# A change to a kernel

A Trainium2 kernel in Tile. Each change is traced through the code before it is run; then its result is given, and at the end why.

## The inputs

From the reference program:

~~~python
D_MODEL = 2048
BATCH = 1
SEQ = 256
DEPTH = 1
HEAD_DIM = 128
N_HEADS_SB = (D_MODEL // HEAD_DIM) // 2
N_HEADS_DSA = (D_MODEL // HEAD_DIM) - N_HEADS_SB
SB_WIDTH = N_HEADS_SB * HEAD_DIM
DSA_WIDTH = N_HEADS_DSA * HEAD_DIM
IDX_HEADS = 16
IDX_DIM = 64
TOPK_MAX = 256
ROPE_THETA = 500000.0
ROPE_FRACTION = 4
D_FF = 5504
CONV_WIDTH = 3
Q_BLOCK = 128
EPS = 1e-6
NEG_BIG = -1e30
COL_SIZES = (
    SB_WIDTH, SB_WIDTH, SB_WIDTH,
    DSA_WIDTH, HEAD_DIM, HEAD_DIM,
    IDX_HEADS * IDX_DIM, IDX_DIM,
    IDX_HEADS,
)
IN_COLS = sum(COL_SIZES)
SPLIT_POINTS = tuple(int(v) for v in np.cumsum(COL_SIZES)[:-1])
_first_inputs = first_inputs
_narrow_inputs = first_inputs
DEPTH_2 = 2
CHUNK = 64
A_HEADS = 6
A_DIM = A_HEADS * HEAD_DIM
B_HEADS = 6
B_Q_LORA = 512
B_KV_LORA = 256
B_NOPE = 128
B_ROPE = 64
B_V = 128
B_DIM = B_HEADS * B_V
ROPE_THETA_2 = 10000.0
C_HEADS = 4
C_QK = 64
C_V = 2 * C_QK
C_DIM = C_HEADS * C_V
REL_BUCKETS = 32
REL_MAX_DIST = 128
def setup_inputs(seed=0):
    out = dict(first_inputs(seed))
    for name, value in second_inputs(seed + 1).items():
        if name != "x":
            out[name + "_2"] = value
    return out
def setup_inputs(seed=0):
    import zlib
    import numpy as np
    out = dict(_drawn_inputs(seed))
    spreads = {}
    factors = {'norm_g_2': 8.0,
     'b_forget_2': 4.833,
     'mla_q_norm_g_2': 8.0,
     'w_uq_2': 4.701,
     'mla_kv_norm_g_2': 8.0,
     'w_ukv_2': 3.452,
     'lambda_q1_2': 8.0,
     'lambda_k1_2': 8.0,
     'lambda_q2_2': 64.0,
     'lambda_k2_2': 64.0,
     'diff_subln_g_2': 8.0,
     'rel_bias_2': 2.907,
     'final_norm_g_2': 8.795}
    for name, (base, spread) in spreads.items():
        noise = np.random.default_rng([zlib.crc32(name.encode()), seed]).standard_normal(out[name].shape)
        drawn = base * np.exp(spread * noise) if base else spread * noise
        out[name] = __import__('jax').numpy.asarray(drawn.astype(out[name].dtype))
    for name, factor in factors.items():
        out[name] = (out[name] * factor).astype(out[name].dtype)
    return out
~~~

## The kernel

This version passes the check below. Parts that the changes do not touch are left out, as marked.

~~~python
import math
from collections import deque
import numpy as np
import concourse.bass as bass
import concourse.tile as tile
from concourse import mybir
from concourse._compat import with_exitstack
F32 = mybir.dt.float32
F32R = mybir.dt.float32r
I32 = mybir.dt.int32
AF = mybir.ActivationFunctionType
ALU = mybir.AluOpType
AX = mybir.AxisListType
D = 2048
T = 256
P = 128
KD = D // P
D_FF = 5504
NFF = D_FF // P
FF_CHUNKS = ((0, 15), (15, 14), (29, 14))
TOPK = 64
NIN1 = 5456
EPS = 1e-6
NEG = -1e30
MARK = -3e38
BIG = 3e38
A_H, B_H, C_H = 6, 6, 4
IN_SIZES = (768, 768, 768, 6, 768, 512, 256, 64, 768, 512, 512, 512, 512)
IN_OFF = [0]
for _n in IN_SIZES:
    IN_OFF.append(IN_OFF[-1] + _n)
(O_AQ, O_AK, O_AV, O_AF, O_AG, O_CQ, O_CKV, O_KR, O_BG, O_DQ, O_DK, O_DV, O_DG, NIN2) = IN_OFF
COLUMNS = (
    ("c", 16), ("norm1_g", 16), ("b_ada", 96), ("sb_norm_g", 8), ("dsa_norm_g", 8), ("norm2_g", 16), ("final_norm_g", 16), ("norm_g_2", 32),
    ("mla_q_norm_g_2", 8), ("mla_kv_norm_g_2", 4), ("diff_subln_g_2", 2), ("final_norm_g_2", 16), ("conv_w0", 86), ("conv_w1", 86), ("conv_w2", 86), ("conv_b", 86),
)
TWO_PI = 2.0 * math.pi
LN_SET = "natural_log_exp_and_others"
CST = {}
LANES = 3
RAW, AHEAD, HIGH_AHEAD = 7, 4, 3
GAP = {"diff": 2, "sb": 1}
ADA_FIFO = 3
ADA_PARTS = (0, 1, 2, 4, 8, 12, 16)
ADA_ENGINES = "TTTPTTPPPTTTTT"
ADA_STEPS = ((0, 6, 8), (6, 17, 16), (17, 31, 16), (31, 46, 16), (46, 88, 60))
# ... lines 47 to 57 stand in the diff
    n = np.abs(rel)
    base = np.where(rel > 0, 16, 0)
    edges = (8, 12, 16, 23, 32, 46, 64, 91)
    large = 7 + sum((n >= e).astype(np.int64) for e in edges)
    return base + np.where(n < 8, n, large)
def _constants():
    cols = []
    def put(name, a):
        full = np.zeros((P, a.shape[1]), np.float32)
        full[: a.shape[0]] = a
        CST[name] = (sum(c.shape[1] for c in cols), a.shape[1])
        cols.append(full)
    i = np.arange(P)
    put("ident", np.eye(P, dtype=np.float32))
    put("ntri", np.where(i[:, None] >= i[None, :], -1.0, 0.0))
    put("st01", (i[:, None] < i[None, :]).astype(np.float32))
    put("stneg", np.where(i[:, None] < i[None, :], 0.0, NEG))
    put("causal", np.concatenate([np.zeros((P, P)), np.where(i[None, :] <= i[:, None], 0.0, NEG)], 1))
    put("chunk", np.concatenate([np.zeros((P, P)), np.where(i[None, :] // 64 <= i[:, None] // 64, 0.0, NEG)], 1))
    def swap(width, rot):
        m = np.zeros((P, P), np.float32)
        for b in range(0, P, width):
            for j in range(rot):
                m[b + (j + rot // 2) % rot, b + j] = 1.0
        return m
    dup = np.concatenate([np.eye(64), np.eye(64)], 1)
    pix, pb = swap(64, 16), swap(64, 64)
    put("perm1", np.concatenate([np.pad(dup, ((0, 64), (0, 0))), np.pad(np.concatenate([pix[:64, :64]] * 2, 1), ((0, 64), (0, 0)))], 1))
    put("perm2", np.concatenate([pb, np.pad(dup, ((0, 64), (0, 0))), np.pad(np.concatenate([pb[:64, :64]] * 2, 1), ((0, 64), (0, 0)))], 1))
    def freq(width, rot, theta):
        half = rot // 2
        f = (np.float64(theta) ** (-np.arange(half) / half)).astype(np.float32)
        col, sign = np.zeros((P, 1), np.float32), np.zeros((P, 1), np.float32)
        for b in range(0, P, width):
            col[b : b + half, 0] = f
            col[b + half : b + rot, 0] = f
            sign[b : b + half, 0] = -1.0
            sign[b + half : b + rot, 0] = 1.0
        return col, sign
    fds, sds = freq(128, 32, 500000.0)
    fix, six = freq(64, 16, 500000.0)
    put("freq", np.concatenate([fds, fix, sds, six], 1))
    fb, sb = freq(64, 64, 10000.0)
    ang = (np.arange(T, dtype=np.float32)[None, :] * fb).astype(np.float32).astype(np.float64)
    put("rope2", np.concatenate([np.cos(ang), np.sin(ang) * sb], 1))
    onehot = np.zeros((32, 384), np.float32)
    rel = np.arange(-255, 128)
    onehot[_t5_bucket(rel), np.arange(383)] = 1.0
    put("onehot", onehot)
    return np.ascontiguousarray(np.concatenate(cols, 1).astype(np.float32))
class Lane:
    def __init__(self, psum, pool, n):
        self.psum, self.pool, self.n = psum, pool, n
    def ps(self, which, shape):
        return self.psum.tile(shape, F32, tag=f"l{self.n}{which}", name=f"l{self.n}{which}")
    def sb(self, tag, shape, dt=F32):
        return self.pool.tile(shape, dt, tag=f"l{self.n}_{tag}", name=f"l{self.n}_{tag}")
class Side:
    def __init__(self, lanes):
        self.lanes = lanes
        self.run = [None] * len(lanes)
        self.wait = deque()
# ... lines 120 to 124 left out
        self.open = {}
    def spawn(self, group, fn, after=()):
        self.open[group] = self.open.get(group, 0) + 1
        if group == "ada":
            self.wait.appendleft((group, fn, after))
        else:
            self.wait.append((group, fn, after))
    def pick(self, n):
        for j, (group, fn, after) in enumerate(self.wait):
            if self.tick >= self.next.get(group, 0) and not any(self.open.get(a, 0) for a in after):
# ... lines 135 to 140 left out
    def resume(self, n):
# ... lines 142 to 145 left out
        except StopIteration:
            self.run[n] = None
            self.open[group] -= 1
# ... lines 149 to 169 left out
    def drain(self, *groups):
        while any(self.open.get(g, 0) for g in groups):
# ... lines 172 to 175 left out
        while any(r is not None for r in self.run) or self.wait:
            self.advance()
            self.late()
class Step:
# ... lines 180 to 195 left out
    def views(self, raw, split):
        at, k0, out = 0, 0, []
        whole = all(n == T for _, n, _ in self.parts)
        for kc, n in [(sum(k for k, _, _ in self.parts), T)] if whole else [(k, n) for k, n, _ in self.parts]:
            out.append((raw[:, at : at + kc * n].rearrange("p (k n) -> p k n", n=n), split[:, k0 : k0 + kc, :n]))
            at, k0 = at + kc * n, k0 + kc
        return out
@with_exitstack
def kernel_body(ctx, tc, I, out, plan):
    nc = tc.nc
    cst = I["constants"]
    PE, ACT, DVE = nc.tensor, nc.scalar, nc.vector
    cp = ctx.enter_context(tc.tile_pool(name="cp", bufs=1))
    sp = ctx.enter_context(tc.tile_pool(name="sp", bufs=1))
    wp = ctx.enter_context(tc.tile_pool(name="wp", bufs=1))
# ... lines 211 to 214 left out
    side = Side([Lane(pp, lp, n) for n in range(LANES)])
    XT = cp.tile([P, KD, T], F32, name="XT")
    def slot(tag, name):
        return sp.tile([P, 2, T], F32, tag=tag if isinstance(tag, str) else f"s{tag}", name=name)
    class Act:
# ... lines 220 to 226 left out
        def H(self, k):
            return self.both(k)[:, 0, :]
        def L(self, k):
            return self.both(k)[:, 1, :]
    def b2(t, n=2):
        return t.unsqueeze(1).broadcast_to([t.shape[0], n, t.shape[1]])
    def ring(name, shape=(P, 2, T)):
        return lp.tile(list(shape), F32, tag="w", bufs=3, name=name)
# ... lines 235 to 254 left out
    def split(dst, src, scale=None):
        h, l = dst
        ACT.activation(h, src, AF.Copy) if scale is None else ACT.activation(h, src, AF.Identity, scale=scale)
        if scale is None:
            DVE.tensor_tensor(l, src, h.bitcast(F32), ALU.subtract)
        else:
            DVE.scalar_tensor_tensor(l, src, scale, h.bitcast(F32), op0=ALU.mult, op1=ALU.subtract)
    def rsqrt(L, dst, ms, n, pre=None, w=T):
# ... lines 263 to 268 left out
        ACT.activation(r, ms, AF.Ln, scale=1.0 / n, bias=EPSC)
        DVE.tensor_scalar(e, ms, -0.5 / n, -0.5 * EPS, op0=ALU.mult, op1=ALU.add)
        ACT.activation(r, r, AF.Exp, scale=-0.5)
        DVE.tensor_tensor(e, e, r, ALU.mult)
        DVE.tensor_tensor(e, e, r, ALU.mult)
        DVE.scalar_tensor_tensor(dst, e, 1.5, r, op0=ALU.add, op1=ALU.mult)
# ... lines 275 to 280 left out
    for j in range(0, KD, 4):
        nc.sync.dma_start(XT[:, j : j + 4, :], I["x"][:, j : j + 4, :])
    posi = sp.tile([P, T], I32, tag="m3l", name="posi")
    nc.gpsimd.dma_start(posi, bass.AP(tensor=I["positions"].tensor, offset=I["positions"].offset, ap=[[0, P], [1, T]]))
    MOD = cp.tile([P, 96], F32, name="MOD")
# ... lines 286 to 306 left out
    BLOCKS = [(f"k{k0}", k0 * P, D + k0 * P, (k1 - k0) * P) for k0, k1 in zip(ADA_PARTS, ADA_PARTS[1:])]
    BLOCKS += [(f"b{b}", 1024 * b, 1024 * b + 512, 512) for b in (4, 5)]
    BLOCKS += [(f"n{k0}", 3 * D + k0 * P, 4 * D + k0 * P, 512) for k0 in range(0, KD, 4)]
# ... lines 310 to 317 left out
    def ada_view(t, o0, o1, n):
        w = o1 - o0
        lo = o0 - o0 % w
        return t[:, lo : lo + 2 * w].rearrange("p (h c) -> p h c", h=2)[:, :, o0 - lo : o0 - lo + n]
# ... lines 322 to 326 left out
    def ada_finish(L, blk, acc):
# ... lines 328 to 337 left out
        dst, bias = (ada_view(t, blk[1] // P, blk[2] // P, 2 * nj).rearrange("p h (a j) -> p h a j", j=nj) for t in (MOD, col("b_ada", 0, 96)))
        src = ps.rearrange("p j (h a r) -> p h a j r", h=2, a=2)[:, :, :, :, 0]
        for h in range(2):
            DVE.tensor_tensor(dst[:, h], src[:, h], bias[:, h], ALU.add)
        yield
        ada_done.add(blk[0])
    def ada_on_pe(L, blk):
        w = blk[3]
        acc = L.ps("a", [P, w // 2])
        for k0 in range(0, KD, 1024 // w):
            while not (len(ada_fifo) > 1 and ada_fifo[1][3] + 1 <= ada["tick"]):
                yield
            for k in range(k0, k0 + 1024 // w, 512 // w):
# ... lines 351 to 355 left out
    def ada_eat(most=9):
        while most and ada_fifo and ada_fifo[0][3] + 1 <= ada["tick"]:
            most -= 1
            (blk, engine), k, raw, _ = ada_fifo[0]
            if engine == "P":
                if ada["busy"] is None and k == 0:
                    ada["busy"] = blk
                    side.spawn("ada", lambda L: ada_on_pe(L, blk))
# ... lines 364 to 368 left out
            if k == (1, nj - 1, 1):
                dst, bias = (ada_view(t, blk[1] // P, blk[2] // P, nj) for t in (MOD, col("b_ada", 0, 96)))
                DVE.tensor_tensor(dst, SUMS[:, :, :nj, 0], bias, ALU.add)
# ... lines 372 to 376 left out
            return wp.tile([P, 1024], F32, tag="raw", bufs=RAW, name="ada")
        tag, n = ("wl", 3) if ada["taken"] < 4 else ("wh", HIGH_AHEAD + 1)
        return wp.tile([P, 1024], F32, tag=tag, bufs=n, name="ada")
# ... lines 380 to 402 left out
    def mod(part, m):
        return MOD[:, part * 16 + m : part * 16 + m + 1]
    steps = []
    def mm_feature(ps, act, ks, n, first, last):
        blocks = [(m, min(P, n - m * P)) for m in range((n + P - 1) // P)]
        def go(wh, wl):
            order = [(j, m) for m in range(len(blocks)) for j in range(len(ks))] if last else [(j, m) for j in range(len(ks)) for m in range(len(blocks))]
            for j, m in order:
# ... lines 411 to 413 left out
                    for x, (a, b) in enumerate(((wh, act.H(k)), (wh, act.L(k)), (wl, act.H(k)))):
                        PE.matmul(o, a[:, j, wsl], b, start=first and j == 0 and m == 0 and x == 0,
                                  stop=last and j == len(ks) - 1 and x == 2, skip_group_check=True)
        return go
    def mm_halves(ps, act, ks, first, last):
        def go(wh, wl):
            order = [(j, m) for m in range(2) for j in range(len(ks))] if last else [(j, m) for j in range(len(ks)) for m in range(2)]
            for j, m in order:
                msl = slice(m * P, (m + 1) * P)
                end = last and j == len(ks) - 1
                PE.matmul(ps[0][m], wh[:, j, msl], act.both(ks[j]), start=first and j == 0, stop=False, skip_group_check=True)
                PE.matmul(ps[0][m][:, 1, :], wl[:, j, msl], act.H(ks[j]), start=False, stop=end, skip_group_check=True)
        return go
    def mm_token(ps, act, ks, n, first, last):
        def go(wh, wl):
            for j, k in enumerate(ks):
                for tt in range(2):
                    tsl = slice(tt * P, (tt + 1) * P)
                    for x, (a, b) in enumerate(((act.H(k), wh), (act.L(k), wh), (act.H(k), wl))):
                        PE.matmul(ps[0][:, tt, :n], a[:, tsl], b[:, j, :n],
                                  start=first and j == 0 and tt == 0 and x == 0,
                                  stop=last and j == len(ks) - 1 and x == 2, skip_group_check=True)
        return go
    def unit(loads, n, ks, act, evac, token=False, pre=None, kc=4, koff=0, pre_at=0, delay=0, halves=None):
        ps = [None]
        pieces = [ks[i : i + kc] for i in range(0, len(ks), kc)]
        for i, pk in enumerate(pieces):
            first, last = i == 0, i == len(pieces) - 1
            parts = [(len(pk), n, [(o, w, name, row + (pk[0] - koff) * P, c) for o, w, name, row, c in loads])]
            if halves:
                core = mm_halves(ps, act, pk, first, last)
            elif token:
                core = mm_token(ps, act, pk, n, first, last)
            else:
                core = mm_feature(ps, act, pk, n, first, last)
# ... lines 449 to 454 left out
            steps.append(Step(parts, mm, (lambda: evac(ps[0])) if last else None, pre if i == pre_at else None, delay))
    def mat(name, c0, n, row=0):
        return [(0, n, name, row, c0)]
    G = {}
    HALF = (Act("m", 0, 4), Act("a", 0, 0))
    MIX, H2 = Act("m"), Act("a")
# ... lines 461 to 468 left out
    def start_x():
        ps = side.lanes[-1].ps("b", [P, T])
        ada["tick"] += 1
        for j in range(4):
            x = [XT[:, 4 * j + 2 * h : 4 * j + 2 * h + 2, :] for h in range(2)]
            sq, more = ring("sq"), slot(f"a{5 + j % 2}h", "more")
# ... lines 475 to 481 left out
    def keep_busy(L, which, n, rhs=None):
        ps = L.ps(which, [P, T])
        for _ in range(n):
            PE.matmul(ps, ones, XT[:, 0, :] if rhs is None else rhs, start=True, stop=True)
    def ms_ps(L, acc, which="b"):
# ... lines 487 to 491 left out
    def rope_tables():
# ... lines 493 to 498 left out
        DVE.tensor_scalar(g, g, magic, None, op0=ALU.subtract)
# ... lines 500 to 509 left out
        for j in range(2):
            ACT.activation(COS1[:, j, :], g[:, j, :], AF.Sin, bias=HALFPI, scale=-1.0)
# ... lines 512 to 516 left out
    def h_tile(act, k, RS, a, sh, pool=False):
        t = ring("ht", (P, T))
        if pool:
            nc.gpsimd.tensor_tensor(t, XT[:, k, :], RS, ALU.mult)
            nc.gpsimd.tensor_scalar(t, t, a[:, k : k + 1], None, op0=ALU.mult)
        else:
            DVE.scalar_tensor_tensor(t, XT[:, k, :], a[:, k : k + 1], RS, op0=ALU.mult, op1=ALU.mult)
        b = mod(sh, k)
        ACT.activation(act.H(k), t, AF.Identity, bias=b)
        DVE.scalar_tensor_tensor(act.L(k), t, b, act.H(k).bitcast(F32), op0=ALU.add, op1=ALU.subtract)
    def acol(dst, lo, n, part, gname):
        DVE.scalar_tensor_tensor(dst[:, lo : lo + n], MOD[:, part * 16 + lo : part * 16 + lo + n], 1.0, col(gname, lo, n), op0=ALU.add, op1=ALU.mult)
# ... lines 529 to 543 left out
    def first_tile(k):
        x = xn[:, k, :]
        v = ring("hv", (P, T))
        a, b = a1[:, k : k + 1], mod(0, k)
        ACT.activation(HALF[0].H(k), x, AF.Identity, bias=b, scale=a)
        DVE.tensor_scalar(v, x, a, b, op0=ALU.mult, op1=ALU.add)
        DVE.tensor_tensor(HALF[0].L(k), v, HALF[0].H(k).bitcast(F32), ALU.subtract)
# ... lines 551 to 556 left out
    def rope_tile(L, s, perm, R, cos, sin, nt=2):
# ... lines 558 to 566 left out
        DVE.tensor_tensor(t[:R, :nt], src, b2(sin[:R], nt), ALU.mult)
        DVE.tensor_tensor(s[:R, :nt], s[:R, :nt], b2(cos[:R], nt), ALU.mult)
# ... lines 569 to 600 left out
    def indexer(L, qt):
# ... lines 602 to 604 left out
        for g in range(4):
            ps = [L.ps("ab"[j], [P, 2, T]) for j in range(2)]
            for m in range(2):
                for j in range(2):
                    po = 64 * j
                    PE.matmul(ps[j][:, m, :n], S[f"qix{g}"][po : po + 64, m, tsl], kix[po : po + 64, :n], start=True, stop=True)
# ... lines 611 to 635 left out
    def softmax(L, z, Pt, masks, scale, tag=""):
        mx = L.sb("mx" + tag, [P, 2])
        sm = L.sb("sm" + tag, [P, 2])
        for qt, (a, b) in enumerate(QS):
            DVE.tensor_tensor_reduce(Pt[:, a:b], z[:, a:b], masks[qt], -scale, BIG, ALU.add, ALU.min, mx[:, qt : qt + 1])
        for qt, (a, b) in enumerate(QS):
            ACT.activation(Pt[:, a:b], Pt[:, a:b], AF.Exp, bias=mx[:, qt : qt + 1], scale=-1.0, accum_out=sm[:, qt : qt + 1])
# ... lines 643 to 663 left out
    def merge(L, o, idx, g, acc, first):
        mix_pair(idx // 2)
        ACT.activation(MIX.H(idx), o, AF.Identity, scale=g)
        DVE.scalar_tensor_tensor(MIX.L(idx), o, g, MIX.H(idx).bitcast(F32), op0=ALU.mult, op1=ALU.subtract)
# ... lines 668 to 684 left out
    def dsa_head(L, h):
        z = L.ps("a", [P, 384])
        s = S[f"qds{h // 2}"]
        scores(z, [(s[:, h % 2, :], S["kvds"][:, 0, :])])
        yield True
        Pt = L.sb("t3", [P, 384])
        sel = selm.rearrange("p a b -> p (a b)")
        rc = softmax(L, z, Pt, (sel[:, 0:P], sel[:, P:]), P**-0.5)
        for qt, (a, b) in enumerate(QS):
            DVE.tensor_scalar(Pt[:, a:b], Pt[:, a:b], rc[:, qt : qt + 1], None, op0=ALU.mult)
        yield
        yield
        o = yield from pv(L, Pt, lambda tt: vds[:, tt, :])
        if done["d"] == 0:
            free.extend([f"m{j}{x}" for j in range(4) for x in "hl"])
        merge(L, o, 8 + h, col("dsa_norm_g", h), sqd, done["d"] == 0)
        done["d"] += 1
        done[h] = 1
        if done.get(h ^ 1):
            free.append(f"s{1 + h // 2}")
    def sb_head(L, h):
        z = L.ps("a", [P, 384])
        q, k = S[f"qsb{h // 2}"][:, h % 2, :], S[f"ksb{h // 2}"][:, h % 2, :]
        v = S[f"vsb{h // 2}"]
        hs = slice((h % 2) * P, (h % 2 + 1) * P)
        PE.matmul(z[:, 0:T], k[:, 0:P], q, start=True, stop=False, skip_group_check=True)
        PE.matmul(z[:, T:384], k[:, P:T], q[:, P:T], start=False, stop=False, skip_group_check=True)
        for a in (0, T):
            PE.matmul(z[:, a : a + P], ident, STNEG, start=False, stop=False, skip_group_check=True)
        yield True
        e = L.sb("t1", [P, 384])
        s = L.sb("t3", [P, 384])
        ACT.activation(e, z, AF.Abs)
        ACT.activation(e, e, AF.Exp, scale=-1.0)
        ACT.activation(e, e, AF.Ln, bias=ONE)
        DVE.scalar_tensor_tensor(s, z, 0.0, e, op0=ALU.max, op1=ALU.add)
        yield
        yield
        PE.matmul(z[:, 0:T], NTRI, s[:, 0:T], start=False, stop=False, skip_group_check=True)
        PE.matmul(z[:, P:T], NONE_, s[:, T:384], start=False, stop=False, skip_group_check=True)
        PE.matmul(z[:, T:384], NTRI, s[:, T:384], start=False, stop=True, skip_group_check=True)
        yield True
        w = L.sb("t2", [P, 384])
        ACT.activation(w, z, AF.Exp)
        yield
        o = L.ps("b", [P, T])
        PE.matmul(o, v[:, 0, hs], w[:, 0:T], start=True, stop=False, skip_group_check=True)
        PE.matmul(o[:, P:T], v[:, 1, hs], w[:, T:384], start=False, stop=True, skip_group_check=True)
        yield True
        merge(L, o, h, col("sb_norm_g", h), sqs, done["s"] == 0)
        done["s"] += 1
        done[8 + h] = 1
        if done.get(8 + (h ^ 1)):
            free.extend([f"s{5 + h // 2}", f"a{h // 2}l", f"a{h // 2}h"])
    def in_evac(name, i, first, last, how, scale=None, then=None):
        R = 80 if name == "small" else P
        nt = 1 if name == "small" else 2
        def ev(ps):
            if first:
                S[name] = slot(i, name)
            s = S[name][:R, :nt]
            f = scale if last and scale is not None else 1.0
            if how == "add":
                DVE.tensor_tensor(s, ps[:R, :nt], s, ALU.add)
            else:
                ACT.activation(s, ps[:R, :nt], AF.Copy, scale=f)
            if last and then:
                then()
        return ev
    def rope_now(name, perm, R, cos, sin, nt=2):
        def go():
            s, t = S[name][:R, :nt], ring("rot")[:R, :nt]
            DVE.stream_shuffle(t, s, perm)
            DVE.tensor_tensor(t, t, b2(sin[:R], nt), ALU.mult)
            DVE.tensor_tensor(s, s, b2(cos[:R], nt), ALU.mult)
            DVE.tensor_tensor(s, s, t, ALU.add)
        return go
    def h_part(L, lo, n):
        acol(a1, lo, n, 1, "norm1_g")
        yield
# ... lines 765 to 776 stand in the diff
        side.spawn("rds", vds_tok)
    def both(*fs):
        def go():
            for f in fs:
                f()
        return go
    class Whole:
        both = staticmethod(lambda k: HALF[k // 8].both(k))
        H = staticmethod(lambda k: HALF[k // 8].H(k))
        L = staticmethod(lambda k: HALF[k // 8].L(k))
    units = []
    def u(*args, **kw):
        units.append((args, kw))
    u("small", 5376, 80, "m0l", then=lambda: side.spawn("rix", small1))
    for j in range(4):
        then = rope_now(f"qix{j}", SIX, 96, COSI, SINI)
        u(f"qix{j}", 4352 + 256 * j, 256, f"m{j}h", then=both(then, after_qix) if j == 3 else then)
    u("kvds", 4096, 256, 0, then=kvds_job)
    for j in range(4):
        then = rope_now(f"qds{j}", SDS, 32, COSD, SIND)
        u(f"qds{j}", 3072 + 256 * j, 256, 1 + j, then=both(then, after_qds) if j == 3 else then)
    for j in range(4):
        u(f"ksb{j}", 1024 + 256 * j, 256, f"a{j}l")
        u(f"qsb{j}", 256 * j, 256, 5 + j, scale=P**-0.5)
        def heads(j=j):
            for h in (2 * j, 2 * j + 1):
                side.spawn("sb", lambda L, h=h: sb_head(L, h), after=("rix", "rds", "idx"))
            if j == 3:
                side.spawn("rss", lambda L: rs_o(L, sqs, RSs), after=("sb",))
        u(f"vsb{j}", 2048 + 256 * j, 256, f"a{j}h", then=heads, token=True)
    hstart = {}
    BANK_ALL = [("mm", 2), ("mm", 2)] + [(f"l{n}{x}", 1) for n in range(LANES) for x in "ab"]
    open_at = []
    def in_unit(n, k0, k1, how, bank, held, kc=4):
        (name, c0, w, i), kw = units[n][0], dict(units[n][1])
        first, last = k0 == 0, k1 == KD
        nt = (w + P - 1) // P
        R = min(w, P)
        token = kw.pop("token", False)
        end = n not in held if k0 == 0 else True
        ps = held.get(n) or [None]
        ev = in_evac(name, i, first or n in held, last, how, **kw)
        out = []
        def prep():
            ps[0] = pp.tile([P, 2, T], F32, tag=bank[0], bufs=bank[1], name=bank[0])
            if how == "put":
                ACT.copy(ps[0][:R], S[name][:R] if nt == 2 else b2(S[name][:R, 0, :]))
        for k in range(k0, k1, kc):
            ks = list(range(k, min(k + kc, k1)))
            start, stop = k == k0 and (k0 == 0 or how == "add"), k + kc >= k1 and end
            core = (mm_token if token else mm_feature)(ps, Whole, ks, w, start, stop)
            extra = None
            if w < P and stop:
                def extra(wh, k=ks[0]):
                    PE.matmul(ps[0][:R, 1, :], wh[:, 0, :R], Whole.H(k), start=False, stop=True, skip_group_check=True)
            def mm(wh, wl, core=core, extra=extra):
                core(wh, wl)
                if extra:
                    extra(wh)
            st = Step([(len(ks), w, [(0, w, W_IN, ks[0] * P, c0)])], mm, (lambda: ev(ps[0])) if stop else None,
                      prep=prep if k == k0 and bank else None)
            out.append(st)
        return out
    held, turn, at = {}, 0, 0
    for lo, hi, k0, k1, how in IN_PASSES:
        fresh = k0 == at and k0 > 1
        at = max(at, k1)
        if fresh:
            hstart[len(steps) - LEAD_IN] = (f"k{k0}",), f"hk{k0}", lambda L, k0=k0, n=k1 - k0: h_part(L, k0, n)
        here, kw = [], k1 - k0
        for n in range(lo, hi):
            if k1 <= 2 and n < 8:
                if k0 == 0:
                    held[n] = [None]
                bank = BANK_ALL[n] if k0 == 0 else None
            elif k1 < 12 and lo < 17:
                bank = (BANK_ALL[:2] + BANK_ALL[4:6])[turn % 4]
                turn += 1
            else:
                bank = BANK_ALL[0]
            here.append(in_unit(n, k0, k1, how, bank, held, kc=min(4, kw)))
        if k0 == 1:
            held.clear()
        if kw < 4:
            g = 4 // kw
            here = [Step.join([x[0] for x in here[j : j + g]], kw) for j in range(0, len(here), g)]
        else:
            here = [st for x in here for st in x]
        if fresh:
            here[0].pre = lambda k0=k0: side.drain(f"hk{k0}")
        if k1 == 12 and lo == 0:
            open_at.append(len(steps) + len(here) + 2)
        steps.extend(here)
    n_in = len(steps)
    sq1 = acc
    a2 = cp.tile([P, KD], F32, name="a2")
    def add_sq(acc, src, u, scale=None):
        sq = ring("sq")
        if scale is None:
            ACT.activation(sq, src, AF.Square)
        else:
            for j in range(2):
                ACT.activation(sq[:, j], src[:, j], AF.Square, scale=scale[j])
        if u == 0:
            nc.gpsimd.tensor_copy(acc, sq)
        else:
            nc.gpsimd.tensor_tensor(acc, acc, sq, ALU.add)
    def wout_evac(u, RS, last):
        def ev(ps):
            t = ring("wo")
            x = XT[:, 2 * u : 2 * u + 2, :]
            late = last and u >= 6
            if late:
                sq = side.lanes[8 - u].sb("t1", [P, 2, T])
                G["lastsq"] = G.get("lastsq", []) + [sq]
            for j in range(2):
                DVE.scalar_tensor_tensor(t[:, j], ps[:, j, :], mod(2, 2 * u + j), RS, op0=ALU.mult, op1=ALU.mult)
                if late:
                    DVE.tensor_tensor(x[:, j], x[:, j], t[:, j], ALU.add)
                    ACT.activation(sq[:, j], x[:, j], AF.Square)
            if not late:
                DVE.tensor_tensor(x, x, t, ALU.add)
                if last:
                    add_sq(sq1, x, u)
                if last and u == 5:
                    ada_until(*norm2_blocks(*FF_PARTS[:2]))
# ... lines 903 to 909 stand in the diff
    def norm2():
        flush()
        side.close(1)
        L = side.lanes[0]
        RS2 = G["RS2"] = cp.tile([P, T], F32, tag="RSa", name="RS2")
        ps = L.ps("b", [P, T])
        for x, q in enumerate([sq1[:, 0], sq1[:, 1]] + [sq[:, j] for sq in G["lastsq"] for j in range(2)]):
            PE.matmul(ps, ones, q, start=x == 0, stop=x == 5)
        keep_busy(L, "a", 5)
        rsqrt(L, RS2, ps, D)
# ... lines 920 to 930 stand in the diff
        side.drain(*groups)
    def h2_rest(L, k0, k1):
        acol(a2, k0, k1 - k0, 4, "norm2_g")
        yield
        for k in range(k0, k1):
            h_tile(H2, k, G["RS2"], a2, 3, pool=k % 2 == 1)
            yield
    W_OUT = ("w_out", 0)
    for half, RS in ((1, RSd), (0, RSs)):
        ks = list(range(8 * half, 8 * half + 8))
        groups = ("dsa", "rsd") if half else ("sb", "rss")
        for u_ in range(8):
            unit(mat(W_OUT, 256 * u_, 256), 256, ks, MIX, wout_evac(u_, RS, half == 0),
                 pre=(lambda g=groups, h=half: wout_start(g, h)) if u_ == 0 else None)
    n_wout = len(steps)
    W_UP, W_DOWN = ("w_up", 0), ("w_down", 0)
    partial = {}
    BANKS = (("mm", "mm"), ("l1a", "l1b"))
    banks = iter(n % 2 for n in range(1000))
    def fold(dst, ps, more=False):
        for m in range(2):
            a = dst[:, m, :]
            if more:
                DVE.tensor_tensor(a, ps[m][:, 0, :], a, ALU.add)
            else:
                ACT.copy(a, ps[m][:, 0, :])
            DVE.tensor_tensor(a, ps[m][:, 1, :], a, ALU.add)
    def part_evac(pair):
        def ev(ps):
            if pair in partial:
                fold(partial[pair], ps, more=True)
            else:
                partial[pair] = slot(f"m{pair // 2 + 1}{'hl'[pair % 2]}" if pair < 14 else 8 + len([x for x in FF_TWICE if 14 <= x < pair]), "part")
                fold(partial[pair], ps)
        return ev
    def up_evac(act, pair, j):
        def ev(ps):
            def gen():
                nonlocal ps
                if pair in partial:
                    part_evac(pair)(ps)
                    ps = partial[pair]
                else:
                    halves, ps = ps, ring("fu")
                    fold(ps, halves)
                y = ring("fy")
                for m in range(2):
                    c = pair + NFF * m
                    ACT.activation(y[:, m], ps[:, m, :], AF.Identity, bias=col("conv_b", c), scale=col("conv_w2", c))
                for m in range(2):
                    c = pair + NFF * m
                    DVE.scalar_tensor_tensor(y[:, m, 1:], ps[:, m, : T - 1], col("conv_w1", c), y[:, m, 1:], op0=ALU.mult, op1=ALU.add)
                    DVE.scalar_tensor_tensor(y[:, m, 2:], ps[:, m, : T - 2], col("conv_w0", c), y[:, m, 2:], op0=ALU.mult, op1=ALU.add)
                yield
                g = y[:, 0]
                ACT.activation(g, g, AF.Silu)
                DVE.tensor_tensor(g, g, y[:, 1], ALU.mult)
                split((act.H(j), act.L(j)), g)
                yield
            g = gen()
            next(g)
            soon.append(lambda: next(g))
# ... lines 993 to 996 left out
    def down_evac(nxt, u, c):
        def ev(ps):
# ... lines 999 to 1003 left out
            if c == 2:
                for j in range(2):
                    m = 2 * u + j
                    DVE.scalar_tensor_tensor(XT[:, m, :], down[u][:, j, :], mod(5, m), XT[:, m, :], op0=ALU.mult, op1=ALU.add)
                ms = [2 * u, 2 * u + 1]
                for m in ms:
                    split((nxt.H(m), nxt.L(m)), XT[:, m, :], scale=fgn[:, m : m + 1])
                x = XT[:, 2 * u : 2 * u + 2, :]
                add_sq(sq1, x, u)
                add_sq(sq2, x, u, scale=[col("final_norm_g", m) for m in ms])
        return ev
    def up_unit(pair, k0, k1, evac, pre=None):
        unit([(0, P, W_UP, 0, pair * P), (P, P, W_UP, 0, D_FF + pair * P)], 256,
             list(range(k0, k1)), H2, evac, pre=pre, halves=BANKS[next(banks)])
    def ff_pass(k0, k1):
        if k0:
            hstart[len(steps) - LEAD_FF] = norm2_blocks(k0, k1), f"h2{k0}", lambda L: h2_rest(L, k0, k1)
        return (lambda: side.drain(f"h2{k0}")) if k0 else norm2
    for k0, k1 in zip(FF_PARTS, FF_PARTS[1:-1]):
        pre = ff_pass(k0, k1)
        for n, pair in enumerate(FF_TWICE):
            up_unit(pair, k0, k1, part_evac(pair), pre=None if n else pre)
            if k0 == 0 and n == 1:
# ... lines 1027 to 1029 left out
                for x in range(1, len(H2_TILES) - 1):
                    steps[n_wout + x].pre = lambda x=x: h2_tiles(*H2_TILES[x : x + 2])
    def opened():
        side.shut = ()
    XA = [Act("a"), Act("a")]
    for c, (f0, nf) in enumerate(FF_CHUNKS):
        GV = Act("m")
        for j in range(nf):
            pair = f0 + j
            up_unit(pair, FF_PARTS[-2] if pair in FF_TWICE else 0, KD, up_evac(GV, pair, j), pre=None if pair else ff_pass(*FF_PARTS[-2:]))
# ... lines 1040 to 1051 left out
    def block2_consts():
        rp = cp.tile([P, 2 * T], F32, tag="k2", name="rope2")
        nc.gpsimd.dma_start(rp, cst[:, CST["rope2"][0] : CST["rope2"][0] + 2 * T])
        G["cosb"], G["sinb"] = rp[:, :T], rp[:, T:]
        pm = cp.tile([P, 4 * P], F32, tag="k3", name="perm2")
        nc.gpsimd.dma_start(pm[:, : 3 * P], cst[:, CST["perm2"][0] : CST["perm2"][0] + 3 * P])
        G["pb"], G["dupi"], G["dupb"] = (pm[:, j * P : (j + 1) * P] for j in range(3))
        G["chunk"] = const("chunk", tag="selm")
# ... lines 1060 to 1065 left out
        G["bf"] = bf
# ... lines 1067 to 1070 left out
        G["oh"], G["rb"], G["lamin"] = oh, rb, lam
    def t5_job(L):
        block2_consts()
        yield
        lam = G["lamin"]
# ... lines 1076 to 1080 left out
        G["lamd"] = d
# ... lines 1082 to 1084 left out
        PE.matmul(ps[:4], G["rb"][:32, :], G["oh"][:32], start=True, stop=True)
# ... lines 1086 to 1100 left out
        DVE.tensor_tensor(t5, t5, b2(G["chunk"], 4), ALU.add)
        G["t5"] = t5
        yield
    def rs_cols(L, RS, dst, hold=0):
# ... lines 1105 to 1112 left out
    def first_rs(L):
# ... lines 1114 to 1123 left out
        RSX = G["rsx"] = cp.tile([P, T], F32, tag="RSa", name="RSX")
        rsqrt(L, r2, ps2, D, pre=q)
        DVE.tensor_tensor(RSX, r1, r2, ALU.mult)
        side.spawn("rsc", lambda L: rs_cols(L, RSX, rsx, 3), after=("rsx",))
        side.spawn("x2", lambda L: second_x(L, r1))
        yield
    def second_x(L, r1):
        for m in range(KD):
            DVE.scalar_tensor_tensor(XT[:, m, :], XT[:, m, :], col("final_norm_g", m), r1, op0=ALU.mult, op1=ALU.mult)
# ... lines 1133 to 1135 left out
        ACT.activation(e, G["lamd"], AF.Exp)
        nl = cp.tile([P, 2], F32, name="lamv")
        gl = cp.tile([P, 2], F32, name="gl")
        for l in range(2):
            li = 0.8 - 0.6 * math.exp(-0.3 * l)
            DVE.scalar_tensor_tensor(nl[:, l : l + 1], e[:, l, 0:1], li, e[:, l, 1:2], op0=ALU.add, op1=ALU.subtract)
            DVE.tensor_scalar(gl[:, l : l + 1], col("diff_subln_g_2", l), 1.0 - li, None, op0=ALU.mult)
        G["lam"], G["gl"] = nl, gl
        yield
    def layer_rs(L):
# ... lines 1146 to 1148 left out
        RSX = G["rsx"]
        rsqrt(L, RSX, ps, D)
        side.spawn("rsc", lambda L: rs_cols(L, RSX, rsx, 3), after=("rsx",))
        yield
    def layer(l):
# ... lines 1154 to 1158 left out
        last = l == 1
# ... lines 1160 to 1162 left out
        def fm_evac(name, i, RS, scale=None, then=None, nt=2, R=P, need=False):
            def ev(ps):
# ... lines 1165 to 1167 left out
                rs = RS() if callable(RS) else RS
                if scale is None:
                    DVE.tensor_tensor(s[:R, :nt], ps[:R, :nt], b2(rs[:R], nt), ALU.mult)
                else:
                    DVE.scalar_tensor_tensor(s[:R, :nt], ps[:R, :nt], scale, b2(rs[:R], nt), op0=ALU.mult, op1=ALU.mult)
# ... lines 1173 to 1175 left out
        def tm_evac(name, i, rcol, then=None):
            def ev(ps):
                side.drain("rsc")
                s = S2[name] = slot(i, name)
                for tt in range(2):
                    ACT.activation(s[:, tt], ps[:, tt, :], AF.Copy, scale=rcol[:, tt : tt + 1])
# ... lines 1182 to 1184 left out
        RSX = lambda: G["rsx"]
        def small2(s):
# ... lines 1187 to 1190 left out
            def kr(L):
                yield from rope_dup(L, S2["krd"], s[:, 0, :], G["dupi"], G["dupb"], G["cosb"], G["sinb"])
            def af(L):
# ... lines 1194 to 1197 left out
                DVE.tensor_scalar(x[r], s[r, 0, :], G["bf"][r, l : l + 1], None, op0=ALU.add)
                ACT.activation(e[r], x[r], AF.Abs)
                ACT.activation(e[r], e[r], AF.Exp, scale=-1.0)
                ACT.activation(e[r], e[r], AF.Ln, bias=ONE[r])
                DVE.scalar_tensor_tensor(e[r], x[r], 0.0, e[r], op0=ALU.min, op1=ALU.subtract)
# ... lines 1203 to 1212 left out
            side.spawn("sm2", kr)
            side.spawn("sm2", af)
# ... lines 1215 to 1217 left out
        def fox(L, h):
# ... lines 1219 to 1225 left out
            M = L.sb("t2", [P, 384])
# ... lines 1227 to 1236 left out
        def mla(L, h):
# ... lines 1238 to 1245 left out
            ch = G["chunk"]
# ... lines 1247 to 1252 left out
        def diff(L, h):
# ... lines 1254 to 1262 left out
            t5 = G["t5"][:, h, :]
# ... lines 1264 to 1268 left out
            DVE.tensor_scalar(r2, r2, G["lam"][:, l : l + 1], None, op0=ALU.mult)
            for qt, (a, b) in enumerate(QS):
                DVE.tensor_scalar(P2[:, a:b], P2[:, a:b], r2[:, qt : qt + 1], None, op0=ALU.mult)
                DVE.scalar_tensor_tensor(P1[:, a:b], P1[:, a:b], r1[:, qt : qt + 1], P2[:, a:b], op0=ALU.mult, op1=ALU.subtract)
# ... lines 1273 to 1276 left out
            ACT.activation(oq, o, AF.Copy)
# ... lines 1278 to 1283 left out
            rs = L.sb("t2", [P, 384])[:, :T]
            rsqrt(L, rs, ps, P)
            DVE.scalar_tensor_tensor(oq, oq, G["gl"][:, l : l + 1], rs, op0=ALU.mult, op1=ALU.mult)
        H, CQ, M = XA[l], Act("m", 0, 5), Act("m")
        R = {}
        unit([(0, 64, W, 0, O_KR), (64, 6, W, 0, O_AF)], 70, kd, H,
             fm_evac("sm", 11, RSX, then=small2, nt=1, R=70, need=True),
             pre=lambda: (opened(), side.spawn("rsx", first_rs if l == 0 else layer_rs)), pre_at=3, delay=3)
        for j in range(3):
            unit(mat(W, O_AQ + 256 * j, 256), 256, kd, H, fm_evac(f"aq{j}", j, RSX, scale=P**-0.5))
        for j in range(3):
            unit(mat(W, O_AK + 256 * j, 256), 256, kd, H, fm_evac(f"ak{j}", f"m{j}h", RSX))
        for j in range(3):
            def then_a(s, j=j):
                for h in (2 * j, 2 * j + 1):
                    side.spawn("fox", lambda L, h=h: fox(L, h), after=("sm2",))
            unit(mat(W, O_AV + 256 * j, 256), 256, kd, H, tm_evac(f"av{j}", f"m{j}l", rsx, then=then_a), token=True)
        for j in range(2):
            unit(mat(W, O_DQ + 256 * j, 256), 256, kd, H, fm_evac(f"dq{j}", 3 + j, RSX, scale=0.125))
        for j in range(2):
            unit(mat(W, O_DK + 256 * j, 256), 256, kd, H, fm_evac(f"dk{j}", f"m{3 + j}h", RSX))
        for j in range(2):
            def then_c(s, j=j):
                for h in (2 * j, 2 * j + 1):
                    side.spawn("diff", lambda L, h=h: diff(L, h), after=("x2",))
            unit(mat(W, O_DV + 256 * j, 256), 256, kd, H, tm_evac(f"dv{j}", f"m{3 + j}l", rsx, then=then_c), token=True)
        def lora(gname, u, nu):
            def then(s):
                def gen(L):
                    i0 = 2 * u + (2 if nu == 2 else 0)
                    for j in range(2):
                        split((CQ.H(i0 + j), CQ.L(i0 + j)), s[:, j, :], scale=col(gname, 2 * nu * l + 2 * u + j))
# ... lines 1316 to 1323 left out
                    if u == nu - 1:
                        ps = ms_ps(L, acc)
                        yield True
                        rsqrt(L, R["rs", nu], ps, 256 * nu)
                        yield
                        if nu == 1:
                            yield from rs_cols(L, R["rs", nu], rsk)
                side.spawn("lora", gen)
            return then
        def lora_start():
            side.drain("x2")
            side.open["kv"] = 1
            R["rs", 2] = cp.tile([P, T], F32, tag="RSb", name="RSQ")
            R["rs", 1] = cp.tile([P, T], F32, tag="RSc", name="RSK")
# ... lines 1338 to 1340 left out
        for j in range(2):
            unit(mat(W, O_CQ + 256 * j, 256), 256, kd, H,
                 fm_evac(f"cq{j}", lambda j=j: R["x0"][:, 2 * j : 2 * j + 2, :], RSX, then=lora("mla_q_norm_g_2", j, 2)),
                 pre=lora_start if j == 0 else None)
        unit(mat(W, O_CKV, 256), 256, kd, H, fm_evac("ckv", 10, RSX, then=lora("mla_kv_norm_g_2", 0, 1)))
        GATES = [(O_AG, "aq", 0, j) for j in range(3)] + [(O_BG, "qn", 6, j) for j in range(3)] + [(O_DG, "dq", 12, j) for j in range(2)]
        WHERE = (11, lambda: R["x1"][:, 0:2, :], lambda: R["x1"][:, 2:4, :], 10, 8, 9, 11, 10)
        def gate(i):
            off, oname, i0, j = GATES[i]
            def then(s):
                def gen(L):
# ... lines 1352 to 1355 left out
                    for m in range(2):
                        k = i0 + 2 * j + m
                        split((M.H(k), M.L(k)), sg[:, m, :])
                    yield
                side.spawn("gate", gen, after=("kv", "fox", "diff", "mla"))
# ... lines 1361 to 1368 left out
            unit(mat(W, off + 256 * j, 256), 256, kd, H, fm_evac(f"g{i}", WHERE[i], RSX, then=then), pre=pre)
# ... lines 1370 to 1373 left out
        def rs_of(nu):
            return lambda: R["rs", nu]
# ... lines 1376 to 1378 left out
        def rope_b(name, nt=2):
            return lambda s: side.spawn("rb", lambda L: rope_tile(L, S2[name], G["pb"], P, G["cosb"], G["sinb"], nt=nt))
# ... lines 1381 to 1386 left out
        for j in range(3):
            def then_b(s, j=j):
                for h in (2 * j, 2 * j + 1):
                    side.spawn("mla", lambda L, h=h: mla(L, h), after=("rb", "sm2"))
                if j == 2:
                    side.open["kv"] = 0
# ... lines 1393 to 1399 left out
        if not last:
            def wo_evac(u):
                def ev(ps):
                    x = XT[:, 2 * u : 2 * u + 2, :]
                    DVE.tensor_tensor(x, x, ps, ALU.add)
                    for m in (2 * u, 2 * u + 1):
                        split((XA[1].H(m), XA[1].L(m)), XT[:, m, :], scale=col("norm_g_2", 16 + m))
# ... lines 1407 to 1410 left out
        else:
            fin = {}
            def fin_evac(u):
                def ev(ps):
                    x = XT[:, 2 * u : 2 * u + 2, :]
# ... lines 1416 to 1418 left out
                    else:
                        sq = fin["sq"] = ring("sq")
# ... lines 1421 to 1423 left out
                    for j in range(2):
                        ACT.activation(x[:, j], x[:, j], AF.Copy, scale=col("final_norm_g_2", 2 * u + j))
# ... lines 1426 to 1429 left out
            def finish():
# ... lines 1431 to 1436 left out
                for u in range(8):
                    x = XT[:, 2 * u : 2 * u + 2, :]
                    DVE.tensor_tensor(x, x, b2(r), ALU.mult)
# ... lines 1440 to 1443 left out
    ada_before = [b[0] for b in BLOCKS if b[0][0] == "k"] + ["b4", "b5"] + norm2_blocks(*FF_PARTS[:2])
    def spread(lo, hi, count):
        for x in range(count):
            steps[lo + x * (hi - lo) // count].ada += 1
    at = 0
    for lo, hi, count in ADA_STEPS:
        spread(lo, hi, count)
        at += count
    spread(n_in, n_wout - 4, sum(KD * b[3] // 512 for b in BLOCKS if b[0] in ada_before) - at + ADA_EXTRA)
    for lo, hi, count in ADA_FFN_STEPS:
        spread(n_wout + lo, n_wout + hi, count)
    steps[n_wout + T5_AT].pre = lambda: side.spawn("t5", t5_job)
# ... lines 1456 to 1466 left out
    bufs = {}
# ... lines 1468 to 1474 left out
            w = wp.tile([P, 4 * T], F32, tag="raw", bufs=RAW, name="raw")
            fetch(w, st.parts)
            bufs[j] = w
    def high(j):
        if 0 <= j < N:
# ... lines 1480 to 1482 left out
            for a, h in st.views(w, wh):
                ACT.activation(h, a, AF.Copy)
            bufs[j] = (w, wh)
    def low(j):
        if 0 <= j < N:
# ... lines 1488 to 1490 left out
            for (a, h), (_, l) in zip(st.views(w, wh), st.views(w, wl)):
                DVE.tensor_tensor(l, a, h.bitcast(F32), ALU.subtract)
            bufs[j] = (wh, wl)
    side.shut = (1,)
# ... lines 1495 to 1511 left out
    DVE.tensor_tensor(xn[:, 0], XT[:, 0, :], RS1, ALU.mult)
    first_tile(0)
    low(0)
    DVE.tensor_tensor(xn[:, 1], XT[:, 1, :], RS1, ALU.mult)
# ... lines 1516 to 1522 left out
    for i in range(N):
# ... lines 1524 to 1526 left out
        if i in hstart:
            blocks, group, job = hstart[i]
            ada_until(*blocks)
            side.spawn(group, job)
# ... lines 1531 to 1571 left out
    for at, n, parts in plan:
# ... lines 1573 to 1599 left out
~~~

## The check

Each version is built for the chip and then run in the instruction-level simulator with its race detector on. The run must end, and the outputs must be finite and agree with the reference within bounds. A version can fail by a data race, a semaphore race, a deadlock, NaN or inf, wrong values, a read of memory that it has not written, or a refusal by the build. The simulator fills memory that was never written with NaN and refuses most reads of bytes that still belong to an earlier tile. Tile gives a tile its slot at its first write; tiles of one tag take their slots in the order in which the code first writes them, while other ready work may be reordered; a deadlock over slots is found when the kernel is built. The race detector takes semaphore waits and drains, with what follows from them, as order. Queue order serves between TensorE's matmuls and transposes, except in the row-tile case below; on another engine it does not order a compute instruction's write after an earlier compute instruction's read, whatever the distance. It also counts as data races, when nothing orders them, two engines on one PSUM bank and 32-partition quadrant, reads included; two matmuls from different row tiles of one tiling mode into one bank and quadrant; and two Pool instructions in which different Q7 cores both read or both write the same 16 partitions, the cores being counted from each operand's start partition. A wait on an engine's compute instruction covers its earlier compute instructions. Most reads of SBUF or PSUM bytes last written under another tensor's name are refused, padding included.

## Change 1, to the kernel above

~~~diff
--- before.py
+++ after.py
@@ -47,11 +47,11 @@
 ADA_EXTRA = 11
 ADA_FFN_STEPS = ((2, 26, 21), (80, 230, 32))
 IN_PASSES = ((0, 8, 0, 1, ""), (0, 8, 1, 2, ""), (8, 22, 0, 2, ""), (0, 22, 2, 4, "put"), (0, 17, 4, 8, "put"),
-             (0, 5, 8, 12, "put"), (17, 22, 4, 8, "put"), (5, 10, 8, 12, "put"), (0, 5, 12, 16, "put"), (5, 10, 12, 16, "put"), (10, 17, 8, 16, "put"), (17, 22, 8, 16, "put"))
+             (0, 5, 8, 12, "put"), (17, 22, 4, 8, "put"), (5, 10, 8, 12, "put"), (5, 10, 12, 16, "put"), (0, 5, 12, 16, "put"), (10, 17, 8, 16, "put"), (17, 22, 8, 16, "put"))
 IN_WIDE = 8
 FF_TWICE = (0, 1, 3, 4, 7, 9, 10, 12, 13, 16, 18, 22, 24)
 FF_PARTS = (0, 8, 16)
-H2_TILES = (0, 4, 5, 8)
+H2_TILES = (0, 4, 6, 8)
 LEAD_IN, LEAD_FF = 4, 9
 T5_AT = 180
 def _t5_bucket(rel):
@@ -765,12 +765,14 @@
         for k in range(lo, lo + n):
             h_tile(HALF[k // 8], k, RS1, a1, 0)
             yield
+    side.open["qix"] = 1
     def after_qix():
+        side.open["qix"] = 0
         for qt in (1, 0):
             side.spawn("idx", lambda L, qt=qt: indexer(L, qt), after=("rix",))
     def after_qds():
         for h in range(8):
-            side.spawn("dsa", lambda L, h=h: dsa_head(L, h), after=("rds", "idx"))
+            side.spawn("dsa", lambda L, h=h: dsa_head(L, h), after=("rds", "qix", "idx"))
         side.spawn("rsd", lambda L: rs_o(L, sqd, RSd), after=("dsa",))
     def kvds_job():
         rope_now("kvds", SDS, 32, COSD, SIND, nt=1)()
@@ -903,7 +905,7 @@
                     acol(a2, 0, FF_PARTS[1], 4, "norm2_g")
                     G["xa"] = [slot(f"m{6 + j // 2}{'hl'[j % 2]}", "xa") for j in range(4)]
                     for k in range(FF_PARTS[1]):
-                        ACT.activation(G["xa"][k // 2][:, k % 2], XT[:, k, :], AF.Copy, scale=a2[:, k : k + 1])
+                        nc.gpsimd.tensor_scalar(G["xa"][k // 2][:, k % 2], XT[:, k, :], a2[:, k : k + 1], None, op0=ALU.mult)
         return ev
     def norm2_blocks(k0, k1):
         return [f"n{k}" for k in range(k0, k1, 4)]
@@ -920,11 +922,18 @@
         keep_busy(L, "a", 1, RS2)
         h2_tiles(*H2_TILES[:2])
     def h2_tiles(lo, hi):
-        for k in range(lo, hi):
-            t = ring("ht", (P, T))
-            (nc.gpsimd if k % 2 else DVE).tensor_tensor(t, G["xa"][k // 2][:, k % 2], G["RS2"], ALU.mult)
-            ACT.activation(H2.H(k), t, AF.Identity, bias=mod(3, k))
-            DVE.scalar_tensor_tensor(H2.L(k), t, mod(3, k), H2.H(k).bitcast(F32), op0=ALU.add, op1=ALU.subtract)
+        for k0 in range(lo, hi, 2):
+            xa, rs = G["xa"][k0 // 2], G["RS2"]
+            if k0 == 0:
+                for j in range(2):
+                    DVE.tensor_tensor(xa[:, j], xa[:, j], rs, ALU.mult)
+                    ACT.activation(H2.H(j), xa[:, j], AF.Identity, bias=mod(3, j))
+            else:
+                DVE.tensor_tensor(xa, xa, b2(rs), ALU.mult)
+                for j in range(2):
+                    ACT.activation(H2.H(k0 + j), xa[:, j], AF.Identity, bias=mod(3, k0 + j))
+            for j in range(2):
+                DVE.scalar_tensor_tensor(H2.L(k0 + j), xa[:, j], mod(3, k0 + j), H2.H(k0 + j).bitcast(F32), op0=ALU.add, op1=ALU.subtract)
     def wout_start(groups, half):
         if half:
             ada_until("b4", "b5")
~~~

### Trace

1. The diff, hunk by hunk.
- `IN_PASSES`: the passes `(0, 5, 12, 16)` and `(5, 10, 12, 16)` change places. It touches the order of steps, the PSUM tag "mm", and the moments at which the `then` jobs of units 0 to 9 run.
- `H2_TILES`: (0, 4, 5, 8) becomes (0, 4, 6, 8).
- `side.open["qix"] = 1`, cleared in `after_qix`. The `dsa` jobs gain "qix" in `after`.
- `wout_evac`: eight writes of `xa` (slots m6h, m6l, m7h, m7l, each [P, 2, T]) move from ACT to Pool.
- `h2_tiles`: pairs of k; the product goes in place into `xa`, and the ring tile "ht" (tag "w") is gone.

2. Does the swap disturb `fresh`? By hand: `at` is 1, 2, 2, 4, 8, then 12 after `(0, 5, 8, 12)`. `(17, 22, 4, 8)` and `(5, 10, 8, 12)` have k0 of 4 and 8, so they are not fresh. `(5, 10, 12, 16)` has k0 = 12 = `at`, so it registers "hk12" at `len(steps) - LEAD_IN`, gives its first step the drain, and sets `at` to 16. `(0, 5, 12, 16)` then is not fresh and comes after that drain. Every step that reads k 12 to 15 still follows it. The list length there is as before the change, so the start position is too. `open_at` is set by `k1 == 12 and lo == 0`, which is untouched.

3. Do the banks and written-bits survive? Both passes have k1 = 16, so `bank` is `BANK_ALL[0]`, tag "mm" with two buffers. Both use "put": `ACT.copy(ps[0][:R], ...)` seeds, and `start` is False because k0 is not 0 and `how` is not "add". Neither swapped pass issues one, so exchanging them removes no set bit. The small unit, 80 columns wide, keeps its `extra` matmul into `[:R, 1, :]`, which clears nothing. This closes on `start, stop = k == k0 and (k0 == 0 or how == "add"), ...`.

4. Who reads S early? Units are 0 small, 1 to 4 qix, 5 kvds, 6 to 9 qds. Each was given its slot in its first evacuation, in the k0 = 0 passes. Unit 5's `ACT.copy` now reads S["kvds"] after its own 8-to-12 evacuation, five steps earlier in the list. The rope tables are now first used at unit 5 in place of unit 1, but unit 5 occupies about the position that unit 1 had; the indices differ by one step at most. The call site of `rope_tables` is left out. COSD and COSI belong to the same tables, as the loop `for j in range(2)` over `COS1[:, j, :]` indicates.

5. Can a `dsa` head start before the selection mask exists? `after_qds` now runs before `after_qix`, since unit 9 finishes before unit 4. With "idx" alone, `self.open.get("idx", 0)` would be 0 and the head would start with `selm` unwritten and would free m0 to m3 too soon. The new key blocks this: `side.open["qix"] = 1` is set while steps are assembled, so `any(self.open.get(a, 0) for a in after)` is true. `after_qix` sets it to 0 and in the same call spawns two "idx" jobs, so there is no gap between the two conditions. "rds" was opened by `kvds_job` at unit 5, before unit 9.

6. Does the wait list stall? The eight `dsa` entries now stand ahead of the "idx" entries. `pick` enumerates the whole of `self.wait` and tests each one, so an ineligible head does not block "idx". "idx" waits for "rix", spawned at unit 0, which comes before unit 4. The `sb` heads, spawned at `vsb`, find "idx" opened already. `drain("dsa", "rsd")` comes in the w_out phase, after unit 4 has cleared "qix". No printed drain waits on "qix" itself. The bodies of `vds_tok` and `small1` are left out; `vds_tok` starts earlier relative to `small1`, and no printed line makes it depend on that job.

7. Is the Pool write of `xa` legal and ordered? `nc.gpsimd.tensor_scalar(xa, XT[:, k, :], a2[:, k : k + 1], None, op0=ALU.mult)` has SBUF operands only, all F32, in the form that `h_tile` uses with `pool=True`. The Trainium skill bars GpSimd from PSUM, and no operand is there. `a2[:, 0:8]` is written by `acol` just above; XT for k 0 to 7 was finished by units u = 0 to 3, and this runs at u == 5 of the last half. Every operand starts at partition 0, so each Q7 core keeps to its own 16 partitions. The cross-engine waits from DVE to Pool and from Pool to DVE are Tile's.

8. Are the slots m6 and m7 free then? They are MIX slots for high k, which half 1 (k 8 to 15) reads; half 0 uses k 0 to 7. The `slot` call is unchanged, so the release of the old tile is the same. Afterwards `part_evac` takes m6h for pair 10 and m7h, m7l for pairs 12 and 13, well after the last read of `xa`. The in-place scheme adds later readers of `xa`, but all are issued in the `h2_tiles` calls, before those pairs.

9. `h2_tiles` by hand. Call (0, 4): k0 = 0 uses `G["xa"][0]`, multiplies each half by `rs` and writes H(0), H(1), then L(0), L(1); k0 = 2 uses `xa[1]` with `b2(rs)` of shape [P, 2, T] against [P, 2, T]. Call (4, 6): k0 = 4, `xa[2]`. Call (6, 8): k0 = 6, `xa[3]`. Each `xa` is multiplied exactly once and every k from 0 to 7 is written. With the old 5 as a bound, the stride of 2 would have touched k 5 twice, so the constant had to change with the loop.

10. Is the in-place multiply safe? Output and first input coincide exactly, and the second input is another tile. The Trainium skill warns of partial overlaps in the two-port modes, and says `tensor_tensor` has no two-port mode; here the element is read before its own write. The DVE reads `xa` afterwards for L, and ACT for H: read-after-write on the tile, which Tile tracks. No later write to `xa` under that name exists. L is (t + b) - H, as before, so the values agree up to unchanged arithmetic.

11. Are tiles 4 to 7 ready when matmuls need them? `range(1, 3)` sets `steps[n_wout + 1].pre` to (4, 6) and `steps[n_wout + 2].pre` to (6, 8). The lines that arrange these steps (1027 to 1029) are left out. Before the change, 4 came at the first and 5 to 7 at the second; now 4 and 5, then 6 and 7. The sets produced by each point contain the old needs: nothing old needed 5 before the second pre, and the full set is still finished there. Tile 5 merely comes sooner.

12. Does removing "ht" hurt? It lightens tag "w" (three buffers); no later tile waits on one of those. The order of first writes in the H2 slots changes from H, L per k to H, H, L, L. The allocation lines of `Act` are left out, but both halves of a k share `both(k)`, and H still comes first for each k in rising order.

13. Weighing. No printed line yields a fault. The riskiest new access is the early spawn of `dsa_head`, which reads `selm` and frees the qix slots; the line `side.open["qix"] = 1` with `after=("rds", "qix", "idx")` closes it. Next is the in-place `xa`, closed by its single multiplication per pair. What remains is the hidden body of `vds_tok`. The forecast is that the version passes.

Verdict before the run: it passes the check (chance of passing: 88 in 100).

### Result

The version passed the check. It also gave the right result on a Trainium2 chip.

## Why change 1 passed

A near version deadlocked:

~~~text
DeadlockException: Deadlock detected!
Tile mix8_2937 (needed by I-2939, InstActivation from kernel.py::666) is waiting for a slot of tag 'm0h' of pool 'sp' (bufs=1); all of that tag's slots are held by qix0_365.
Tile raw_3060 (needed by I-3061, InstDMACopy from kernel.py::304) is waiting for a slot of tag 'raw' (without tag= or offset=, a tile's tag is its name) of pool 'wp' (bufs=7); all of that tag's slots are held by ada_2991, ada_2993, ada_3058, raw_2814, raw_2871, raw_2929, raw_2995.
If the tiles on a line above must be live at the same time, raise bufs= for their tag or give some of them another tag.
  line 1596, in kernel: with tile.TileContext(nc) as tc:
~~~

From that version to this one (the hunks that bear on the fault; 3 others are left out):

~~~diff
--- before.py
+++ after.py
@@ -766,10 +766,12 @@
             h_tile(HALF[k // 8], k, RS1, a1, 0)
             yield
+    side.open["qix"] = 1
     def after_qix():
+        side.open["qix"] = 0
         for qt in (1, 0):
             side.spawn("idx", lambda L, qt=qt: indexer(L, qt), after=("rix",))
     def after_qds():
         for h in range(8):
-            side.spawn("dsa", lambda L, h=h: dsa_head(L, h), after=("rds", "idx"))
+            side.spawn("dsa", lambda L, h=h: dsa_head(L, h), after=("rds", "qix", "idx"))
         side.spawn("rsd", lambda L: rs_o(L, sqd, RSd), after=("dsa",))
     def kvds_job():
~~~

The risk lies in the reordered passes. With `(5, 10, 12, 16)` ahead of `(0, 5, 12, 16)`, unit 9 (`qds3`) runs `after_qds` before unit 4 (`qix3`) runs `after_qix`. The heads' old condition, `after=("rds", "idx")`, treats a group not yet spawned as finished, because `self.open.get(a, 0)` is then 0. A head could therefore run early; the first to finish `pv` puts the `m0` to `m3` tags in `free` and `merge` claims two, while `qix0` to `qix3` still wait for `indexer`.

`side.open["qix"] = 1`, set while the steps are assembled, and "qix" in `after` hold the heads back. `after_qix` clears it in the same call that spawns both "idx" jobs, so no gap opens.

The near version lacks that key. Its message names the result: `mix8_2937` waits for `m0h`, held by `qix0_365`. Index 8 is `8 + h` with h = 0, the first DSA head. `qix0` is released only after all its accessors, and the last of those are written later in the code. The `raw` line is likely the other half: weights for the remaining steps queue behind it. The deciding rule is the code's group count, with Tile's slot release under this kernel's `tc.manual_schedule()`, where an instruction that has to wait holds up everything written after it on its engine. The other differences from the near version do not appear in its message.

The trace in hindsight. The forecast was right. Step 5 decided it: it named both the early start and the early freeing of `m0` to `m3`.

Step 4 is false in "in the k0 = 0 passes": units 0 to 7 are in `held`, so their first evacuation comes in `(0, 8, 1, 2, "")`, with k0 = 1; only 8 and 9 of those it lists get theirs in a k0 = 0 pass.

Step 8 is false in "They are MIX slots for high k": the message puts `mix8` on `m0h`, and the first head frees `m0` to `m3`.

Steps 4, 8, 11 and 12 rested partly on left-out lines (`rope_tables` call, `Act`, step arrangement), step 6 on the `vds_tok` body. The pass settles its doubt about the earlier `vds_tok` for the check, and the chip run gave the right result.

To carry over. When passes are reordered so that one callback spawns jobs before another, check whether each `after` group is already open at that moment, since a group never spawned counts as finished here and its dependants may free slots still in use.
